# A change to a kernel

A Trainium2 kernel in raw Bass. Each change is traced through the code before it is run; then its result is given, and at the end why.

## The inputs

From the reference program:

~~~python
D_MODEL = 1024
BATCH = 1
SEQ = 512
DEPTH = 1
CHUNK = 64
EPS = 1e-6
POOL_WINDOWS = (2, 4, 8, 16)
POOL_WIDTH = D_MODEL
POOL_GROUP = POOL_WIDTH // len(POOL_WINDOWS)
LRU_WIDTH = D_MODEL
LRU_BLOCKS = 16
LRU_BLOCK = LRU_WIDTH // LRU_BLOCKS
CONV_WIDTH = 4
LRU_C = 8.0
SB_HEADS = 8
SB_HEAD_DIM = 128
SB_WIDTH = SB_HEADS * SB_HEAD_DIM
Q_BLOCK = 128
N_BRANCH = 3
IN_COLS = POOL_WIDTH + LRU_WIDTH + 3 * SB_WIDTH + N_BRANCH * D_MODEL
D_FF = ((8 * D_MODEL + 3 * 256 - 1) // (3 * 256)) * 256
DEPTH_2 = 2
HEAD_DIM = 64
MOBA_HEADS = 8
MOBA_BLOCK = 256
MOBA_TOPK = 3
MOBA_QCHUNK = 16
DIFF_HEADS = 4
DIFF_HEAD_DIM = 64
DIL_HEADS = 8
DIL_CONFIGS = ((128, 1), (512, 4), (2048, 16))
DIL_BLOCK = 128
MLA_HEADS = 4
MLA_Q_RANK = 256
MLA_KV_RANK = 128
MLA_NOPE_DIM = 128
MLA_ROPE_DIM = 64
MLA_V_DIM = 128
ROPE_THETA = 10000.0
REL_BUCKETS = 32
REL_MAX_DIST = 1024
N_BIAS_HEADS = MOBA_HEADS + DIFF_HEADS + DIL_HEADS
D_FF_2 = 2816
CONV_WIDTH_2 = 3
NEG = -1e30
def setup_inputs(seed=0):
    out = dict(first_inputs(seed))
    for name, value in second_inputs(seed + 1).items():
        if name != "x":
            out[name + "_2"] = value
    return out
def setup_inputs(seed=0):
    import zlib
    import numpy as np
    out = dict(_drawn_inputs(seed))
    spreads = {}
    factors = {'norm_mix': 3.035,
     'b_gate': 8.0,
     'b_rg': 8.0,
     'b_ig': 8.0,
     'q_norm': 8.0,
     'k_norm': 8.0,
     'norm_ffn': 3.776,
     'even_norm1_2': 4.173,
     'diff_subln_2': 5.131,
     'odd_norm1_2': 8.0,
     'mla_q_norm_2': 8.0,
     'mla_kv_norm_2': 8.0,
     'ffn_norm_2': 3.43,
     'ffn_conv_b_2': 4.972}
    for name, (base, spread) in spreads.items():
        noise = np.random.default_rng([zlib.crc32(name.encode()), seed]).standard_normal(out[name].shape)
        drawn = base * np.exp(spread * noise) if base else spread * noise
        out[name] = __import__('jax').numpy.asarray(drawn.astype(out[name].dtype))
    for name, factor in factors.items():
        out[name] = (out[name] * factor).astype(out[name].dtype)
    return out
~~~

## The kernel

This version passes the check below. Parts that the changes do not touch are left out, as marked.

~~~python
from contextlib import ExitStack
import math
import numpy as np
import concourse.bass as bass
from concourse import mybir
F32 = mybir.dt.float32
F32R = mybir.dt.float32r
ALU = mybir.AluOpType
ACT = mybir.ActivationFunctionType
AX = mybir.AxisListType
P = 128
S = 512
D = 1024
KT = D // P
NB = S // P
# ... lines 16 to 19 left out
CHUNK = KT * 2 * P
DOWN = HALF * P
NEG = -1e30
# ... lines 23 to 26 left out
PIECES = 4
# ... lines 28 to 50 left out
MOBA, DIL, MLA = 8, 16, 24
HEADS = MOBA // 2
# ... lines 53 to 56 left out
def turn_at(g):
    return g // 2 if g < MOBA else g - HEADS
def result_at(g):
    return g // 2 if g < MLA else MLA // 2 + g - MLA
def paired(g):
    return MOBA <= g < MLA
SPARE = {}
for _use in ([("mq", t) for t in range(4)] + [("eturn", 0), ("mq", 4), ("mq", 5), ("eturn", 1), ("mq", 6), ("mq", 7)]
# ... lines 65 to 72 stand in the diff
HEAD_SCORES = (0, 1, 3)
NONE = (None, 0, ())
SLOTS = [("rot", 0, ()), ("uq", 4, (0,)), ("uq", 4, (1,)), NONE]
SLOTS += [("uq", 5, (0,)), ("uq", 5, (1,)), ("rot", 1, ()), NONE]
SLOTS += [("oturn", 0, ()), ("uq", 0, (0,)), ("uq", 0, (1,)), ("rot", 2, ())]
# ... lines 78 to 84 stand in the diff
COLS = {}
_at = 0
for _name, _k in [("norm_mix", 8), ("b_gate", 24), ("pool_scale", 8), ("conv_w", 32), ("conv_b", 8), ("b_rg", 8),
                  ("b_ig", 8), ("lru_lambda", 8), ("qk_norm", 16), ("norm_ffn", 8), ("even_norm", 8),
                  ("odd_norm", 8), ("mla_q_norm", 2), ("mla_kv_norm", 1), ("ffn_norm", 16), ("final", 8),
# ... lines 90 to 93 left out
NCOL = _at
def program(nc, wmain, wdown, xin, cols_in, mats_in, rg_in, rope_in, onehot_in, add_in, rel_in, lam_in, out, table):
# ... lines 96 to 110 left out
    cols = place("columns", [P, NCOL])
# ... lines 112 to 117 left out
    gs = place("gate_scaled", [P, 2, S])
# ... lines 119 to 123 left out
    def over(name, shape, tile, dt=F32):
        return place(name, shape, dt, at=arena + int(tile * T))
# ... lines 126 to 130 left out
    yl = over("y_low", [P, KT, S], 0, F32R)
    merged = over("merged", [P, KT, S], 8)
    sq = over("squares", [P, 8, S], 24)
    sp = over("softplus", [P, 2, 3, S], 32)
    wz = over("sb_weights", [P, 3, S], 38)
    sph = over("softplus_high", [P, 2, 3, S], 24, F32R)
    spl = over("softplus_low", [P, 2, 3, S], 32, F32R)
    exact = over("matrices_r", [P, 4, P], 43, F32R)
# ... lines 139 to 146 stand in the diff
    ii = over("i_gate", [P, 2, S], 36)
    tanh = over("tanh", [P, 2, S], 38)
    hl = over("lru_low", [P, KT, S], 24, F32R)
    hh = over("lru_high", [P, KT, S], 32, F32R)
    pu = over("pool_u", [P, 2, 16 + S], 40)
    pa = over("pool_a", [P, 2, 16 + S], 40 + 2 * (16 + S) / S)
    yt = over("y_tokens", [P, NB, D], 24)
    tq = over("probs", [P, NB, S], 32)
# ... lines 155 to 168 left out
    YT = {("eout", 0): 4, ("eout", 1): 0, ("oout", 0): 0, ("oout", 1): 4}
# ... lines 170 to 193 left out
    with ExitStack() as ctx:
        names = {}
        def sem(name):
            if name not in names:
                names[name] = ctx.enter_context(nc.semaphore(name))
            return names[name]
        bank = [ctx.enter_context(nc.psum_tensor(f"bank{b}", [P, S], F32)) for b in range(8)]
# ... lines 201 to 215 left out
        def repeat(eng, rounds, steps=None, per=0):
# ... lines 217 to 219 left out
            first = steps.n if steps else 0
# ... lines 221 to 227 left out
        def col(name, k, n=1):
            if type(k) is int:
                return cols[:, COLS[name] + k:COLS[name] + k + n]
            return cols[:, bass.ds(k + COLS[name], n)]
# ... lines 232 to 235 left out
        def spare_bank(use):
            return bank[SPARE_BANK[use]][:, :]
        def spare_read(use):
            return sem(f"spare_read_{SPARE[use] % 2}")
        def spare_free(eng, *uses):
            for use in uses:
                eng.wait_ge(spare_read(use), SPARE[use] // 2 + 1)
# ... lines 243 to 246 left out
        def probs(g, b):
            n = (b + 1) * P
            if g < MOBA and g % 2:
                return (rope[:, 1, 3 * P:4 * P], gs[:, 0, 0:n], rope[:, 1, 0:n], rope[:, 0, :])[b]
            return tq[:, b, 0:n]
        def turned(g, b):
            if paired(g) and g % 2 == 0:
                return yt[:, b, 0:(b + 1) * P]
# ... lines 255 to 260 stand in the diff
            return qs[:, g % 2, :]
        def stacks(g):
            u = g % 2
            if MOBA - 2 <= g < MOBA:
                return ytr[:, u, 0:S], ytr[:, 2 + u, 0:S], qkr[:, 3 + 4 * u, :]
            swapped = (tmpa_r if g >= DIL else gs_r)[:, 1, :] if u == 0 else tmpa_r[:, 0, :]
            return qs_r[:, u, :], gs_r[:, 0, :] if g >= MLA else tmpb_r[:, u, :], swapped
# ... lines 268 to 279 left out
        def bias(g):
# ... lines 281 to 285 left out
        def _(sp_):
# ... lines 287 to 300 left out
            first, second = slice(0, CHUNK // 2), slice(CHUNK // 2, CHUNK)
            def load_x(n):
                sp_.dma_start(xT[:, 2 * n:2 * n + 2, :], xin[:, 2 * n:2 * n + 2, :]).then_inc(x_landed[n], 16)
            sp_.dma_start(raw[:, 0, first], wmain[0, :, first]).then_inc(begin_landed[0], 16)
            sp_.dma_start(cols[:, :], cols_in).then_inc(cols_landed, 16)
# ... lines 306 to 310 left out
            sp_.dma_start(raw[:, 1, first], wmain[1, :, first]).then_inc(begin_landed[1], 16)
# ... lines 312 to 325 left out
        def _(pe):
# ... lines 327 to 447 left out
            def last_column(chunk0, x, ready, read):
# ... lines 449 to 461 left out
                def spread(h):
# ... lines 463 to 475 left out
                half(1, 1, slice(4, HALF), start=False).then_inc(sem(ready), 1)
                sums(1)
                spread(1)
            def scores(g, b):
# ... lines 480 to 482 left out
                if b == 0:
                    if g < FIRST:
                        pe.wait_ge(sem("q_staged"), g + 1)
                    else:
                        pe.wait_ge(sem("k_low"), min(g, MLA) - FIRST + 1)
# ... lines 488 to 496 left out
                target = score_bank(g, b)
# ... lines 498 to 519 left out
            def values(g, b):
                kind, m, u = UNITS[g]
                if paired(g) and u == 0:
                    return
                v = turn_at(g)
                pe.wait_ge(sem("pt_odd" if b % 2 else "pt_even"), 2 * v + b // 2 + 1)
                if b == 0 and result_at(g):
                    pe.wait_ge(sem("y_read"), result_at(g))
                if paired(g):
                    for k in range(b + 1):
                        for j, turned in enumerate((yt, pts)):
                            at = 64 * j
                            last = pe.matmul(bank[6][at:at + 64, b * P:(b + 1) * P], vt[:, k, m * P + at:m * P + at + 64],
                                             turned[:, b % (2 if j else NB), k * P:(k + 1) * P], start=k == 0, stop=k == b,
                                             tile_position=(0, at))
                    last.then_inc(sem("pv_done"), 1)
                    return
                dh, c = {"diff": (P, m * P + 4 * P), "mla": (P, (4 + 2 * m + u) * P)}[kind]
                for k in range(b + 1):
                    last = pe.matmul(bank[6][:, b * dh:(b + 1) * dh], pts[:, b % 2, k * P:(k + 1) * P],
                                     vt[:, k, c:c + dh], start=k == 0, stop=k == b)
                last.then_inc(sem("pv_done"), 1)
# ... lines 542 to 544 left out
            def head_turn(h):
                target = spare(("eturn", h))
                pe.wait_ge(sem("y_token"), 4 * h + 4)
                turn(target, 4 + h).then_inc(sem("spare_ready"), 1)
# ... lines 549 to 573 left out
            def attend(first, end, values_read=None):
                if values_read:
                    for b in range(NB):
                        if b != 2:
                            pe.wait_ge(sem(values_read[0]), values_read[1] + b + 1)
                        scores(first, b)
                        if b == 1:
                            fill(first, 0)
                for g in range(first, end):
                    for b in range(NB):
                        transposes(g, b)
                        if g + 1 < end:
# ... lines 586 to 594 stand in the diff
                return spare_bank(use)
            def factors(target, n):
                pe.wait_ge(sem("rd_ready"), n + 1)
                for b in range(NB):
                    last = pe.transpose(target[:, b * P:(b + 1) * P], gs[:, n // HEADS, b * P:(b + 1) * P], ident)
                return last
            def turn(target, t):
                for b in range(NB):
                    last = pe.transpose(target[:, b * P:(b + 1) * P], yt[:, b, t * P:(t + 1) * P], ident)
                return last
            def moba_product(t, k):
                target = spare(("mq", t)) if k == 0 else spare_bank(("mq", t))
# ... lines 607 to 610 left out
                if k == KT - 1:
                    last.then_inc(sem("spare_ready"), 1)
# ... lines 613 to 621 left out
            def first_half(name, t, k):
# ... lines 623 to 625 left out
                if k == 3:
                    last.then_inc(sem("spare_ready"), 1)
            def rotate(n):
                pe.wait_ge(sem("roped"), (2, 5, 7)[n])
                pe.matmul(spare(("rot", n)), small_rot, sines[:, n - 1, :] if n else pts[:, 1, :], start=True, stop=True)\
                  .then_inc(sem("spare_ready"), 1)
            def mla_query(j, k):
# ... lines 633 to 637 left out
                if k:
                    last.then_inc(sem("spare_ready"), 1)
            def mla_key(j):
                if j == 0:
                    chunk(0, BASE["mla"] + 1)
                products(spare(("uk", j)), weights(1, j, 1), [(ch[2], cl[2])]).then_inc(sem("spare_ready"), 1)
            def mla_value(b):
                tokens = slice(b * P, (b + 1) * P)
                products(spare(("uv", b)), [(ch[2][:, tokens], cl[2][:, tokens])],
                         [(wh[:, 1, 4 * P:8 * P], wl[:, 1, 4 * P:8 * P])]).then_inc(sem("spare_ready"), 1)
            def token_turn(n):
                factors(spare(("oturn", n)), HEADS + n).then_inc(sem("spare_ready"), 1)
            def fill(g, b):
                if g == MOBA:
                    moba_product(7, 4 + b)
                elif g == 9 and b < 3:
                    if b != 1:
# ... lines 655 to 664 stand in the diff
                    if kind == "rot":
                        rotate(n)
                    elif kind == "uq":
                        for k in ks:
                            mla_query(n, k)
                    elif kind == "oturn":
                        token_turn(n)
                    elif kind == "uk":
# ... lines 673 to 681 left out
            def project_out(name, ready, read, units):
                first = YT[name, 1]
                pe.wait_ge(sem("s_read"), 4 * units)
                for h in range(4):
# ... lines 686 to 690 left out
                    if name == "oout":
                        pe.wait_ge(sem("y_read"), result_at(units) - (3 - h))
                        turn(bank[TURN_BANK[h]], first + h).then_inc(sem("turned"), 1)
                    elif h == 3:
                        factors(spare(("eturn", 7)), 3).then_inc(sem("spare_ready"), 1)
# ... lines 696 to 833 left out
                if t < 2:
                    pe.wait_ge(sem("w_ready"), 21)
                else:
                    pe.wait_ge(sem("lru_conv"), 3 * (t - 2) + 3)
                column("lru", t, t % 2, mixed, "nl_ready" if t == 0 else None)
# ... lines 839 to 845 stand in the diff
                    pe.wait_ge(sem("g2x_read"), 8)
# ... lines 847 to 855 stand in the diff
                else:
                    pe.wait_ge(sem("merged"), t - 1)
                column("g2y", t, 4 + t % 2, branch, "yl0_ready" if t == 0 else None)
            sb_gate(0)
            sb_scores(1)
# ... lines 861 to 879 left out
            for t in range(KT):
                if t < 2:
                    pe.wait_ge(sem("lru_conv"), 3 * KT)
                elif t < 4:
                    pe.wait_ge(sem("lru_sigmoid"), 2 * 6 + 2)
# ... lines 885 to 899 left out
            for n, (kind, m) in enumerate(MIX):
# ... lines 901 to 905 left out
                for t in (2 * m, 2 * m + 1):
# ... lines 907 to 913 left out
                    else:
                        if u >= 2:
                            pe.wait_ge(sem("prod_ready"), u - 1)
                        else:
                            pe.wait_ge(sem("lru_sigmoid"), 2 * KT)
# ... lines 919 to 929 left out
            feature_major("eqk", 4, acts(xh, xl), "eqk_ready", "eqk_read", [], ("xl_ready", KT * 2), norm=2,
                          first=2)
# ... lines 932 to 938 left out
            feature_major("oqk", 6, acts(xh, xl), "oqk_ready", "oqk_read", [], ("xl_ready", KT * 4), norm=4,
                          first=2)
# ... lines 941 to 954 left out
        def _(pool):
            def low(i, n, c, width=S, pieces=range(PIECES)):
# ... lines 957 to 973 left out
            def query(g):
                kind, n, u = UNITS[g]
                half = slice(64 * u, 64 * u + 64)
                if g >= MOBA:
                    pool.wait_ge(sem("s_ready"), 4 * (g - 1) if g > MOBA + 1 else 24)
# ... lines 979 to 985 left out
                if g >= MOBA:
                    pool.wait_ge(sem("s_read"), 4 * (g - 1) if g > MOBA else 24)
# ... lines 988 to 995 left out
            def key_low(g):
                natural, other = halves(g)
                target, source = stacks(g)[1], stack_sources(g)[1]
# ... lines 999 to 1023 left out
            for c in range(2):
                for p in range(PIECES):
                    part = slice(p * S, (p + 1) * S)
                    pool.wait_ge(sem("begin_high") if p < 2 else high_ready, c + 1)
                    pool.tensor_tensor(wl[:, c, part], raw[:, c, part], wh[:, c, part].bitcast(F32), ALU.subtract)\
                        .then_inc(low_ready, 1)
            stage("qk", 8)
            pool.wait_ge(table_ready, 1)
# ... lines 1032 to 1039 stand in the diff
            stage("eqk", 4)
            pool.wait_ge(table_stored, 16)
            begin(0, BASE["ev"] + 2, "eqk_read", 12, 10, 0)
            stage("ev", 4)
            pool.wait_ge(low_ready, PIECES * (BASE["ev"] + 6))
# ... lines 1045 to 1095 left out
        def _(act):
            step = Steps(act, sem("act_step"))
            def refill(c, n, i=0, width=CHUNK):
# ... lines 1099 to 1102 left out
                act.activation(wh[:, c, 0:width], raw[:, c, 0:width], ACT.Copy).then_inc(high_ready, 1)
# ... lines 1104 to 1132 left out
            def ffn(n, v, gain, g0):
# ... lines 1134 to 1136 left out
                for i in repeat(act, FT // 2):
                    for j in range(2):
# ... lines 1139 to 1141 left out
                        else:
                            k = (n - 1) * FT
                            act.activation(tmpa[:, j, :], gs[:, j, :], ACT.Identity,
                                           bias=col("ffn_b", i * 2 + (k + j)),
# ... lines 1146 to 1152 left out
                    for j in range(2):
                        act.wait_ge(sem("f_prod"), i * 2 + (n * (FT + 2) + j + 3))
                        act.activation(tile(ah, i * 2 + j), tmpb[:, j, :], ACT.Copy).then_inc(sem("f_high"), 1)
# ... lines 1156 to 1162 left out
            def last_deviations():
                act.preload_act_table(ACT.Sqrt)
                act.wait_ge(sem("square_added"), KT * 6 - 2)
                for h, tokens in enumerate(token_halves):
# ... lines 1167 to 1170 left out
                    act.activation(last_std[:, 2 * h:2 * h + 2], bank[3][:, 2 * h:2 * h + 2], ACT.Sqrt,
                                   bias=col("eps", 0), scale=1.0 / D).then_inc(sem("std_ready"), 1)
# ... lines 1173 to 1177 left out
            def stack_high(g, part):
                natural, _ = halves(g)
                n = UNITS[g][1]
                if part == 0:
                    if g < MOBA:
                        act.wait_ge(sem("s_ready"), 8 * (g // 2 - 1))
                    elif g < DIL:
                        spare_free(act, ("mq", 2 * n), ("mq", 2 * n + 1))
                        act.wait_ge(sem("s_ready"), max(4 * (g - 1), 24) if g > MOBA + 1 else 24)
# ... lines 1187 to 1192 left out
                target, source = stacks(g)[part], stack_sources(g)[part]
                act.activation(target[natural, :], source[natural, :], ACT.Copy).then_inc(sem("stack_high"), 1)
            def copy_even(g, b):
# ... lines 1196 to 1199 left out
                act.activation(turned(g, b), bank[4][:, 0:(b + 1) * P], ACT.Copy).then_inc(sem("pt_even"), 1)
            def spare_refill(use, c, n, second):
                part = slice(CHUNK // 2, CHUNK) if second else slice(0, CHUNK // 2)
                if not second:
                    if use:
                        act.wait_ge(sem("spare_ready"), SPARE[use] + 1)
# ... lines 1206 to 1209 left out
            def head_turn(h):
                act.wait_ge(sem("spare_ready"), SPARE["eturn", h] + 1)
# ... lines 1212 to 1259 left out
            def diff_scales(h):
# ... lines 1261 to 1266 left out
                act.activation(d, d, ACT.Ln, bias=col("eps", 0), scale=1.0 / P).then_inc(sem("diff_scale"), 1)
                act.wait_ge(sem("diff_scale"), 2 * h + 1)
                act.activation(d, d, ACT.Exp, scale=-0.5).then_inc(sem("diff_scale"), 1)
            def diff_normed(h):
                act.wait_ge(sem("diff_scale"), 2 * h + 2)
                for q in range(NB):
                    y = yt[:, q, (4 + h) * P:(5 + h) * P]
                    act.activation(y, y, ACT.Copy, scale=dss[:, 4 * h + q:4 * h + q + 1]).then_inc(sem("y_token"), 1)
            def refilled(g, second):
# ... lines 1276 to 1283 left out
                elif g == 23:
                    spare_refill(("uv", 3), 1, BASE["mla"] + 3, second)
                elif g == 27:
                    spare_refill(("oout", 3), 0, BASE["oout"] + 2, second)
            def turn_high(name, half, t, source):
                act.activation(YS[name, half][0][t], source, ACT.Copy,
                               scale=col("subln" if name == "eout" else "one_scale", YT[name, half] + t))\
                   .then_inc(sem("turn_high"), 1)
# ... lines 1292 to 1297 stand in the diff
            def token_turn(n):
                act.wait_ge(sem("y_read"), result_at(DIL) + n + 1)
                turn_high("oout", 0, n, spare_bank(("oturn", n)))
# ... lines 1301 to 1317 stand in the diff
                        mla_copy(("uv", n), vt[:, n, S:2 * S])
            def project_out(name, ready, read, v, gain, g0):
                if name == "eout":
                    pair_turn(3)
                else:
# ... lines 1323 to 1333 left out
            def begin(c):
                act.wait_ge(begin_landed[c], 16)
                act.activation(wh[:, c, 0:CHUNK // 2], raw[:, c, 0:CHUNK // 2], ACT.Copy).then_inc(sem("begin_high"), 1)
# ... lines 1337 to 1364 left out
            act.activation(exact[:, :, :], mats[:, 1:5, :], ACT.Copy).then_inc(sem("exact_ready"), 1)
            for t in range(16):
# ... lines 1367 to 1369 left out
                if t == 8:
                    act.wait_ge(sem("lambda_sums"), 2)
                    act.activation(t1, col("lru_lambda", 0, 8), ACT.Abs).then_inc(sem("lambda_abs"), 1)
# ... lines 1373 to 1379 left out
            def normed(t):
                act.wait_ge(sem("nx_ready"), t + 1)
                act.activation(xh[:, t, :], tmpa[:, t % 2, :], ACT.Copy).then_inc(sem("nh_ready"), 1)
            def softplus(h):
# ... lines 1384 to 1391 left out
                for j, (w, z) in enumerate(tiles):
                    act.wait_ge(sem("sp_chain"), at + j + 4)
                    act.activation(w, w, ACT.Ln, bias=1.0).then_inc(sem("ln_ready"), 1)
            n0 = BASE["v"] + 2
            for i in range(2):
                act.wait_ge(sem("v_ready"), 5 * i + 1)
                refill(0, n0 + 2 * i)
                if i == 0:
                    act.wait_ge(sem("qk_var"), 1)
                    act.activation(gs[:, 0, :], gs[:, 0, :], ACT.Sqrt).then_inc(sem("qk_std"), 1)
# ... lines 1402 to 1419 left out
            def sb_output(h):
                act.wait_ge(sem("sy_ready"), h + 1)
                act.activation(qk[:, h, :], bank[6][:, :], ACT.Copy).then_inc(sem("sy_read"), 1)
# ... lines 1423 to 1439 left out
            for t in range(KT):
                act.activation(yh[:, t, :], qk[:, t, :], ACT.Copy).then_inc(sem("yh0_ready"), 1)
            def lru_base(t):
                act.wait_ge(sem("tile"), TILE["lru", t])
                if t >= 2:
                    act.wait_ge(sem("lru_ix"), t - 1)
                act.activation(xc[:, t % 2, :], bank[t % 2][:, :], ACT.Identity, bias=col("conv_b", t),
                               scale=col("conv_w", 24 + t)).then_inc(sem("lru_base"), 1)
            def lru_sigmoids(t):
                act.wait_ge(sem("lru_gate"), t + 1)
# ... lines 1450 to 1457 stand in the diff
                    lru_base(t)
                mix_refill(MIX.index(("lru", m)))
                act.preload_act_table(ACT.Sigmoid)
                for t in pair:
                    act.wait_ge(sem("g2x_read"), t + 1)
                    act.activation(merged[:, t, :], merged[:, t, :], ACT.Sigmoid, bias=col("b_gate", 16 + t))\
# ... lines 1464 to 1466 left out
                for t in pair:
                    act.wait_ge(sem("lru_sigmoid"), 2 * t + 2)
                    act.activation(tanh[:, t % 2, :], rr[:, t % 2, :], ACT.Tanh, scale=decay8[:, t:t + 1])                       .then_inc(sem("lru_tanh"), 1)
                for t in pair:
                    act.wait_ge(sem("lru_tanh"), t + 1)
                    act.activation(rr[:, t % 2, :], rr[:, t % 2, :], ACT.Exp, scale=ndecay8[:, t:t + 1])                       .then_inc(sem("lru_a"), 1)
# ... lines 1473 to 1476 left out
            for t in range(KT + 1):
                if t < KT:
# ... lines 1479 to 1483 left out
                    act.activation(pu[:, t % 2, 16:16 + S], bank[t % 4][:, :], ACT.Copy).then_inc(sem("pool_read"), 1)
# ... lines 1485 to 1488 left out
                if t:
                    act.wait_ge(sem("p_ready_value"), t)
                    act.activation(yh[:, t - 1, :], tmpb[:, (t - 1) % 2, :], ACT.Copy).then_inc(sem("p_high"), 1)
            act.preload_act_table(ACT.Sigmoid)
            for n, (kind, m) in enumerate(MIX):
# ... lines 1494 to 1504 left out
                if kind[2:] == "x":
# ... lines 1506 to 1508 left out
                    for j in range(2):
                        act.wait_ge(sem("tile"), TILE[kind, 2 * m + j])
                        act.activation((gs if m % 2 else tmpa)[:, j, :], bank[4 + j][:, :], ACT.Sigmoid,
                                       bias=col("b_gate", 8 * b + 2 * m + j)).then_inc(sem("gate_ready"), 1)
                for t in (2 * m, 2 * m + 1):
                    if kind == "g0y":
                        act.wait_ge(sem("lru_h"), KT)
                        act.activation(hh[:, t, :], hs[:, t, :], ACT.Copy).then_inc(sem("hh_ready"), 1)
                    if kind == "g1y":
                        act.wait_ge(sem("merged"), 2 * KT + t + 1)
                        act.activation(yh[:, t, :], merged[:, t, :], ACT.Copy).then_inc(sem("yh1_ready"), 1)
# ... lines 1520 to 1543 left out
            for t in range(3):
                act.wait_ge(sem("c_normed"), t + 1)
                act.activation(ch[t], qk[:, 8 + t, :], ACT.Copy).then_inc(sem("ch_ready"), 1)
# ... lines 1547 to 1552 left out
        def _(dve):
            step = Steps(dve, sem("dve_step"))
# ... lines 1555 to 1676 left out
            def stack_low(g, part):
                natural, other = halves(g)
                target, source = stacks(g)[part], stack_sources(g)[part]
# ... lines 1680 to 1702 left out
            def normalised(g):
                kind, n, u = UNITS[g]
                if paired(g):
                    dve.wait_ge(sem("p_ready"), score_at(g, 3) + 1)
                    step(dve.reciprocal(rd[:, u, :], rs[:, u, :]))
                    if u:
                        if MOBA + 1 < g < DIL:
                            dve.wait_ge(sem("spare_ready"), SPARE["eturn", g // 2 - 1] + 1)
                        elif g > DIL + 1:
                            dve.wait_ge(sem("spare_ready"), SPARE["oturn", (g - DIL) // 2 - 1] + 1)
# ... lines 1713 to 1716 left out
                dve.wait_ge(sem("pv_done"), 4 * result_at(g) + 4)
                step(dve.reciprocal(rd[:, u, :], rs[:, u, :]))
                c = (4 + 2 * n + u) * P
                dve.tensor_tensor(yt[:, :, c:c + P], blocks(bank[6][:, :]),
                                  rd[:, u, :].unsqueeze(2).to_broadcast([P, NB, P]), ALU.mult)\
# ... lines 1722 to 1728 stand in the diff
                turn_low("eout", 1, n, spare_bank(("eturn", HEADS + n)), HEADS + n + 1, spare_read(("eturn", HEADS + n)))
            def head_turn(h):
                turn_low("eout", 0, h, spare_bank(("eturn", h)), h + 1, spare_read(("eturn", h)))
            def token_turn(n):
                turn_low("oout", 0, n, spare_bank(("oturn", n)), 8 + n + 1, spare_read(("oturn", n)))
            def attend_heads():
                for b in range(NB):
# ... lines 1736 to 1775 left out
            def moba_copy(t):
                target = t // 2 + 4 * (t % 2)
                dve.wait_ge(sem("spare_ready"), SPARE["mq", t] + 1)
                dve.scalar_tensor_tensor(qk[:, target, :], spare_bank(("mq", t)), col("even_scale", target), rstd[:, :],
                                         ALU.mult, ALU.mult).then_inc(spare_read(("mq", t)), 1)
            def turn_low(name, half, t, source, high, read):
                dve.wait_ge(sem("turn_high"), high)
# ... lines 1783 to 1785 left out
            def half_added(name, t):
                dve.wait_ge(sem("spare_ready"), SPARE[name, t] + 1)
# ... lines 1788 to 1794 left out
            def query_parts(n):
                use = ("uq", 3 + n)
                dve.wait_ge(sem("spare_ready"), SPARE[use] + 1)
# ... lines 1798 to 1802 left out
                dve.sem_inc(spare_read(use), 1)
            def rotated(n):
                x, use = qk[:, 11 + n, :], ("rot", n)
                dve.wait_ge(sem("spare_ready"), SPARE[use] + 1)
                dve.tensor_tensor(x, x, spare_bank(use), ALU.add).then_inc(spare_read(use), 1)
                spare_free(dve, use)
                dve.sem_inc(sem("roped"), 1)
            def spare_out(g, b):
                if (g, b) == (MOBA, 3):
                    moba_copy(7)
                elif g == 9 and b % 2:
                    head_turn(2 + b // 2)
                elif 10 <= g < DIL:
# ... lines 1816 to 1822 stand in the diff
                elif DIL <= g < MLA:
# ... lines 1824 to 1833 stand in the diff
                        query_parts(n - 3)
                elif (g, b) == (MLA, 0):
                    dve.wait_ge(sem("spare_ready"), SPARE["oturn", 3] + 1)
                    pair_normalised(result_at(DIL) + 3, spare_bank(("oturn", 3)))
                elif (g, b) == (MLA, 1):
                    token_turn(3)
                elif g > MLA or g == MLA and b > 1:
# ... lines 1841 to 1843 left out
            def project_out(name, ready, read, v, gain, g0, high):
                if name == "eout":
                    dve.wait_ge(sem("spare_ready"), SPARE["eturn", 7] + 1)
                    pair_normalised(result_at(DIL) - 1, spare_bank(("eturn", 7)))
                    pair_turn(3)
                else:
                    for h in range(4):
                        turn_low(name, 1, h, bank[TURN_BANK[h]][:, :], high + h + 1, sem("turn_read"))
# ... lines 1852 to 1856 left out
                dve.scalar_tensor_tensor(xl[:, t, :], xT[:, t, :], col("norm_mix", t), xh[:, t, :].bitcast(F32),
                                         ALU.mult, ALU.subtract).then_inc(sem("xl_ready"), 1)
# ... lines 1859 to 1906 left out
            rows = ident.rearrange("p (j r) -> p r j", j=4)
# ... lines 1908 to 1930 left out
                dve.scalar_tensor_tensor(tmpa[:, t % 2, :], xT[:, t, :], col("norm_mix", t), rstd[:, :], ALU.mult,
                                         ALU.mult).then_inc(sem("nx_ready"), 1)
# ... lines 1933 to 1938 left out
            def softplus(h):
# ... lines 1940 to 1952 left out
                for x, high, low in zip(*parts):
                    dve.tensor_tensor(low, x, high.bitcast(F32), ALU.subtract).then_inc(sem("sp_ready"), 1)
# ... lines 1955 to 1976 left out
                    dve.scalar_tensor_tensor(x[:, k:S], bank[t % 2][:, 0:S - k], col("conv_w", 8 * (3 - k) + t),
                                             x[:, k:S], ALU.mult, ALU.add).then_inc(sem("lru_conv"), 1)
# ... lines 1979 to 1984 left out
            for m in range(4):
# ... lines 1986 to 1989 left out
                for t in pair:
                    dve.wait_ge(sem("lru_sigmoid"), 2 * t + 2)
                    x = ii[:, t % 2, :]
                    dve.tensor_tensor(x, x, xc[:, t % 2, :], ALU.mult).then_inc(sem("lru_ix"), 1)
# ... lines 1994 to 2035 left out
                        dve.scalar_tensor_tensor(yl[:, t, :], bank[t % 4][:, :], col("pool_scale", t),
                                                 yh[:, t, :].bitcast(F32), ALU.mult, ALU.subtract)\
# ... lines 2038 to 2111 left out
def _columns(v):
    return np.asarray(v).reshape(-1, P).T
# ... lines 2114 to 2118 left out
def _constants():
# ... lines 2120 to 2126 left out
    mats = np.stack([np.ones((P, P)), np.eye(P), -(p[:, None] >= p[None, :]).astype(np.float32),
                     -np.ones((P, P)), np.where(upper > 0, 0.0, NEG), upper, rot, np.tile((p == 15) | (p == 31), (P, 1))], axis=1).astype(np.float32)
# ... lines 2129 to 2136 left out
    add = np.stack([causal] * 12 + [dilated] * 8 + [causal]).astype(np.float32)
# ... lines 2138 to 2141 left out
def _layout(x, norm_mix, w_in, b_gate, w_pool, pool_scale, conv_w, conv_b, w_rg, b_rg, w_ig, b_ig, lru_lambda,
# ... lines 2143 to 2148 left out
    gate = [wi[:, 5 * D + b * D:5 * D + (b + 1) * D] for b in range(3)]
    ffn = lambda l: _pairs(ffn_w_in_2[l][:, FF:], ffn_w_in_2[l][:, :FF])
    uq = mla_w_uq_2[0].reshape(2 * P, 4, 192)
    uq = np.concatenate([uq[:, :, :P].reshape(2 * P, -1), uq[:, :, P:].reshape(2 * P, -1)], axis=1)
# ... lines 2153 to 2161 left out
    main = (_chunks(wi[:, 2 * D:4 * D]) + _halves(wi[:, 4 * D:5 * D]) + [pieces[kind][m] for kind, m in MIX]
            + _chunks(w_out[0]) + _pairs(w_ffn_gate[0], w_ffn_up[0])
            + _chunks(ev[:, 1536:2560]) + _halves(ev[:, 1024:1536]) + _halves(ev[:, 2560:3072])
            + [_chunk(np.concatenate([ev[:, c:c + P], ev[:, S + c:S + c + P]], axis=1)) for c in range(0, S, P)]
            + _rows(even_w_out_2[0], (1, 0)) + ffn(0)
            + _chunks(od[:, 0:1024]) + _chunks(od[:, 1536:1792]) + _chunks(ckv) + _halves(od[:, 1024:1536])
            + [_chunk(uq), _chunk(ukv)] + _rows(odd_w_out_2[0], (0, 1)) + ffn(1))
    assert len(main) == MAIN, (len(main), MAIN)
    downs = _downs(w_ffn_down[0]) + _downs(ffn_w_out_2[0]) + _downs(ffn_w_out_2[1])
# ... lines 2171 to 2177 stand in the diff
    cols += [one] * 4 + [_columns(diff_subln_2)] * 4
    cols += [one] * 16 + ([eighth] * 4 + [one] * 4) * 2 + [eighth] * 4 + [one] * 8
    low_row = (np.arange(P) % 32 >= 16).astype(np.float32)[:, None]
# ... lines 2181 to 2191 stand in the diff
        "wmain": np.stack(main), "wdown": np.stack(downs),
        "x": np.ascontiguousarray(x[0].T.reshape(KT, P, S).transpose(1, 0, 2)),
        "cols": cols, "mats": np.ascontiguousarray(mats), "rg": rg, "rope": np.ascontiguousarray(rope),
        "onehot": onehot, "add": add, "rel": rel,
        "lam": np.ascontiguousarray(np.broadcast_to(diff_lambda_2[0][None], (P, 4, 64))),
# ... lines 2197 to 2209 left out
~~~

## The check

Each version is built for the chip and then run in the instruction-level simulator with its race detector on. The run must end, and the outputs must be finite and agree with the reference within bounds. A version can fail by a data race, a semaphore race, a deadlock, NaN or inf, wrong values, a read of memory that it has not written, or a refusal by the build. The simulator fills memory that was never written with NaN and refuses most reads of bytes that still belong to an earlier tile.

## Change 1, to the kernel above

~~~diff
--- before.py
+++ after.py
@@ -65,8 +65,8 @@
              + [("eturn", 2), ("eturn", 3), ("eout", 0), ("eturn", 4), ("eout", 1), ("eout", 2), ("eturn", 5), ("eout", 3)]
              + [("eout", 4), ("eturn", 6), ("eout", 5), ("eturn", 7)]
              + [("rot", 0), ("uq", 4), ("uq", 5), ("rot", 1), ("oturn", 0), ("uq", 0), ("rot", 2), ("uq", 1), ("uq", 2)]
-             + [("oturn", 1), ("uq", 3)] + [("uk", j) for j in range(4)] + [("uv", 0), ("uv", 1), ("oturn", 2)]
-             + [("uv", 2), ("uv", 3), ("oturn", 3)] + [("oout", t) for t in range(6)]):
+             + [("oturn", 1), ("uq", 3)] + [("uk", j) for j in range(4)] + [("uv", 0), ("oturn", 2)]
+             + [("uv", 1), ("uv", 2), ("uv", 3), ("oturn", 3)] + [("oout", t) for t in range(6)]):
     SPARE[_use] = len(SPARE)
 SPARE_BANK = {use: (7, 2)[n % 2] for use, n in SPARE.items()}
 SCORES = ((0, 0), (1, 0), (0, P), (3, 0))
@@ -78,7 +78,7 @@
 SLOTS += [("uq", j, (k,)) for j in (1, 2) for k in range(2)]
 SLOTS += [("oturn", 1, ()), ("uq", 3, (0,)), ("uq", 3, (1,)), ("uk", 0, ())]
 SLOTS += [("uk", 1, ()), ("uk", 2, ()), ("uk", 3, ()), ("uv", 0, ())]
-SLOTS += [("uv", 1, ()), ("oturn", 2, ()), ("uv", 2, ()), ("uv", 3, ())]
+SLOTS += [("oturn", 2, ()), ("uv", 1, ()), ("uv", 2, ()), ("uv", 3, ())]
 SLOTS += [NONE] * 4
 TURN_BANK = (3, 0, 1, 6)
 OUT_BANK = (7, 2, 3, 0, 1, 6, 4, 5)
@@ -139,8 +139,7 @@
     ident_r, negtri_r, negones_r, negmask_r = (exact[:, j, :] for j in range(4))
     qkrstd = over("qk_rstd_parts", [P, S], 40, F32R)
     both = over("both_parts", [P, 16], 42.25, F32R)
-    rga = over("r_blocks", [P, KT, P], 30)
-    rgb = over("i_blocks", [P, KT, P], 41)
+    gate_blocks = over("gate_blocks", [P, KT, P], 30)
     hs = over("lru_states", [P, KT, S], 24)
     xc = over("conv_out", [P, 2, S], 32)
     rr = over("r_gate_decay", [P, 2, S], 34)
@@ -255,6 +254,8 @@
             return pts[:, b % 2, 0:(b + 1) * P]
         def copy_after(g, b):
             return 4 * result_at(g) + b - (3 if paired(g) and g % 2 == 0 else 1)
+        def late(g):
+            return paired(g) and g % 2 == 1 and g + 1 not in (DIL, MLA)
         def staged(g):
             if g < MOBA and g // 2 % 2:
                 return yt[:, g % 2, 0:S]
@@ -586,9 +587,12 @@
                             scores(g + 1, b)
                         if not values_read or (g, b) != (first, 0):
                             fill(g, b)
+                        if late(g - 1) and b == 1:
+                            values(g - 1, NB - 1)
                         if b:
                             values(g, b - 1)
-                    values(g, NB - 1)
+                    if not late(g):
+                        values(g, NB - 1)
             def spare(use):
                 if SPARE[use] > 1:
                     pe.wait_ge(spare_read(use), SPARE[use] // 2)
@@ -655,10 +659,10 @@
                         head_turn(2 + b // 2)
                 elif g < DIL:
                     at = 4 * (g - 9) + b - 3
-                    if g % 2 == 0 and b == 3:
-                        factors(spare(("eturn", g // 2 - 1)), g // 2 - 5).then_inc(sem("spare_ready"), 1)
                     if at < 24:
                         first_half("eout", at // 4, at % 4)
+                    if g % 2 == 0 and b == 2:
+                        factors(spare(("eturn", g // 2 - 1)), g // 2 - 5).then_inc(sem("spare_ready"), 1)
                 elif g < MLA:
                     at = 4 * (g - DIL) + b
                     kind, n, ks = SLOTS[at]
@@ -839,7 +843,7 @@
             def lru_gates(t):
                 pe.wait_ge(sem("lru_conv"), 3 * t + 3)
                 if t == 0:
-                    pe.wait_ge(sem("rg_landed"), 2 * 16)
+                    pe.wait_ge(sem("rg_landed"), 16)
                     pe.wait_ge(sem("w_ready"), 24)
                 elif t == 1:
                     pe.wait_ge(sem("sy_read"), 8)
@@ -847,9 +851,11 @@
                 else:
                     pe.wait_ge(sem("lru_sigmoid"), 2 * (t - 2) + 2)
                 first = 2 + 4 * (t % 2)
-                pe.matmul(bank[first][:, :], rga[:, t, :], xc[:, t % 2, :], start=True, stop=True)
-                pe.matmul(bank[first + 1][:, :], rgb[:, t, :], xc[:, t % 2, :], start=True,
-                          stop=True).then_inc(sem("lru_gate"), 1)
+                for j in range(2):
+                    rows = slice(64 * j, 64 * j + 64)
+                    last = pe.matmul(bank[first + j][:, :], gate_blocks[rows, t, :], xc[rows, t % 2, :], start=True,
+                                     stop=True, tile_position=(64 * j, 0))
+                last.then_inc(sem("lru_gate"), 1)
             def sb_branch(t):
                 if t < 2:
                     pe.wait_ge(sem("w_ready"), 24)
@@ -1032,8 +1038,7 @@
             pool.dma_start(table[:, :], tt[:, :]).then_inc(table_stored, 16)
             stage("v", 4)
             pool.wait_ge(sem("qk_normed"), 16)
-            pool.dma_start(rga[:, :, :], rg_in[:, 0:KT, :]).then_inc(sem("rg_landed"), 16)
-            pool.dma_start(rgb[:, :, :], rg_in[:, KT:2 * KT, :]).then_inc(sem("rg_landed"), 16)
+            pool.dma_start(gate_blocks[:, :, :], rg_in).then_inc(sem("rg_landed"), 16)
             for name in ("mix", "out", "ffn0"):
                 stage(name, COUNT[name])
             stage("down0", 16)
@@ -1292,6 +1297,9 @@
             def mla_copy(use, target, **kw):
                 act.wait_ge(sem("spare_ready"), SPARE[use] + 1)
                 act.activation(target, spare_bank(use), ACT.Copy, **kw).then_inc(spare_read(use), 1)
+            def spread_copy(use, j):
+                act.wait_ge(sem("spare_ready"), SPARE[use] + 1)
+                act.activation(gs[:, j, :], spare_bank(use), ACT.Copy).then_inc(sem("spread_copied"), 1)
             def pair_turn(n):
                 act.wait_ge(sem("y_read"), HEADS + n + 1)
                 turn_high("eout", 1, n, spare_bank(("eturn", HEADS + n)))
@@ -1301,17 +1309,22 @@
             def spare_out(g, b):
                 if g == 9 and b in (0, 2):
                     head_turn(2 + b // 2)
-                elif MOBA < g < DIL and g % 2 == 0 and b == 3:
-                    pair_turn(g // 2 - 5)
+                elif MOBA < g < DIL and g % 2 == 0 and b >= 2:
+                    if b == 2:
+                        spread_copy(("eturn", g // 2 - 1), 0)
+                    else:
+                        pair_turn(g // 2 - 5)
                 elif (g, b) == (MLA, 0):
                     token_turn(3)
                 elif DIL <= g < MLA:
                     at = 4 * (g - DIL) + b
                     kind, n, ks = SLOTS[at]
+                    if at and SLOTS[at - 1][0] == "oturn":
+                        token_turn(SLOTS[at - 1][1])
                     if kind == "uq" and n < 4 and 1 in ks:
                         mla_copy(("uq", n), mla_qk[:, n, :], scale=192 ** -0.5)
                     elif kind == "oturn":
-                        token_turn(n)
+                        spread_copy(("oturn", n), 1)
                     elif kind == "uk":
                         mla_copy(("uk", n), mla_qk[:, 4 + n, :])
                     elif kind == "uv":
@@ -1450,8 +1463,12 @@
                 if t >= 2:
                     act.wait_ge(sem("lru_h"), t - 1)
                 first = 2 + 4 * (t % 2)
-                act.activation(rr[:, t % 2, :], bank[first][:, :], ACT.Sigmoid, bias=col("b_rg", t))                   .then_inc(sem("lru_sigmoid"), 1)
-                act.activation(ii[:, t % 2, :], bank[first + 1][:, :], ACT.Sigmoid, bias=col("b_ig", t))                   .then_inc(sem("lru_sigmoid"), 1)
+                low, high = slice(0, 64), slice(64, P)
+                for gate, bias, places in ((rr, col("b_rg", t), ((low, low, 0), (high, high, 1))),
+                                           (ii, col("b_ig", t), ((low, high, 0), (high, low, 1)))):
+                    for to, at, j in places:
+                        last = act.activation(gate[to, t % 2, :], bank[first + j][at, :], ACT.Sigmoid, bias=bias[at, :])
+                    last.then_inc(sem("lru_sigmoid"), 1)
             for m in range(4):
                 pair = (2 * m, 2 * m + 1)
                 for t in pair:
@@ -1722,7 +1739,10 @@
                    .then_inc(sem("y_read"), 1)
             def pair_normalised(r, target):
                 spread = gs[:, r // HEADS - 1, :]
-                step(dve.tensor_copy(spread, target))
+                if r % HEADS == HEADS - 1:
+                    step(dve.tensor_copy(spread, target))
+                else:
+                    dve.wait_ge(sem("spread_copied"), r - HEADS - r // (2 * HEADS) + 1)
                 dve.wait_ge(sem("pv_done"), 4 * r + 4)
                 dve.tensor_tensor(target, bank[6][:, :], spread, ALU.mult).then_inc(sem("y_read"), 1)
             def pair_turn(n):
@@ -1816,7 +1836,6 @@
                     if b == 2:
                         half_added("eout", g - 10)
                     if g % 2 == 0 and b == 3:
-                        dve.wait_ge(sem("spare_ready"), SPARE["eturn", g // 2 - 1] + 1)
                         pair_normalised(g // 2 - 1, spare_bank(("eturn", g // 2 - 1)))
                     if g % 2 and b == 0 and g > 10:
                         pair_turn(g // 2 - 5)
@@ -1824,10 +1843,10 @@
                     at = 4 * (g - DIL) + b
                     kind, n, ks = SLOTS[at]
                     if at and SLOTS[at - 1][0] == "oturn":
-                        token_turn(SLOTS[at - 1][1])
-                    if kind == "oturn":
-                        dve.wait_ge(sem("spare_ready"), SPARE["oturn", n] + 1)
+                        n = SLOTS[at - 1][1]
                         pair_normalised(result_at(DIL) + n, spare_bank(("oturn", n)))
+                    if at > 1 and SLOTS[at - 2][0] == "oturn":
+                        token_turn(SLOTS[at - 2][1])
                     if kind == "rot":
                         rotated(n)
                     elif kind == "uq" and n >= 4 and 1 in ks:
@@ -2171,7 +2190,7 @@
     mats, rope, onehot, add, edge = _constants()
     one = np.ones((P, 1), np.float32)
     eighth = 0.125 * one
-    cols = [_columns(v) for v in (norm_mix, b_gate, pool_scale, conv_w, conv_b, b_rg, b_ig, lru_lambda)]
+    cols = [_columns(v) for v in (norm_mix, b_gate, pool_scale, conv_w, conv_b, b_rg, np.asarray(b_ig).reshape(KT, 2, 64)[:, ::-1], lru_lambda)]
     cols += [_columns(q_norm)] * 8 + [_columns(k_norm)] * 8
     cols += [_columns(v) for v in (norm_ffn, even_norm1_2, odd_norm1_2, mla_q_norm_2, mla_kv_norm_2, ffn_norm_2,
                                    final_norm_2, ffn_conv_b_2, ffn_conv_w_2)]
@@ -2181,11 +2200,10 @@
     cols += [one] * 4 + [(1.0 - LAM_INIT) * one] * 4 + [edge, EPS * one, low_row, 1.0 - 2.0 * low_row]
     cols = np.ascontiguousarray(np.concatenate(cols, axis=1), dtype=np.float32)
     assert cols.shape == (P, NCOL), (cols.shape, NCOL)
-    rg = np.zeros((P, 16, P), np.float32)
-    for k, w in enumerate((w_rg[0], w_ig[0])):
-        for t in range(KT):
-            rg[0:64, 8 * k + t, 0:64] = w[2 * t]
-            rg[64:P, 8 * k + t, 64:P] = w[2 * t + 1]
+    rg = np.zeros((P, KT, P), np.float32)
+    for t in range(KT):
+        rg[0:64, t, 0:64], rg[0:64, t, 64:P] = w_rg[0][2 * t], w_ig[0][2 * t]
+        rg[64:P, t, 0:64], rg[64:P, t, 64:P] = w_ig[0][2 * t + 1], w_rg[0][2 * t + 1]
     rel = np.zeros((32, ROWS + 3), np.float32)
     rel[:, 0:20] = rel_bias_2
     return {
~~~

### Trace

**Step 1. Inventory, in diff order.**
- `SPARE`: `("oturn", 2)` moves ahead of `("uv", 1)`, which changes indices 38 and 39 and so banks 7 and 2.
- `SLOTS`: the same swap at slots 24 and 25.
- `rga` and `rgb` become one `gate_blocks` [P, KT, P] at tile 30.
- `late(g)` is new. `attend` moves `values(g-1, 3)` of such heads into the next head (`pv_done`, bank 6).
- PE `fill`: `factors` for even g moves from b==3 to b==2, now after `first_half`.
- `lru_gates`: two K=64 row-tile matmuls, and the `rg_landed` wait drops from 32 to 16.
- Pool: one DMA of `rg_in`.
- ACT: `spread_copy` writes `gs[:, j, :]` and increments `spread_copied`. `spare_out` calls it, and token turns move one slot later.
- ACT `lru_sigmoids`: four half-partition activations.
- DVE `pair_normalised`: copies only for r%4==3, otherwise it waits on `spread_copied`. Two `spare_ready` waits go, and the oturn work shifts a slot.
- Host: `b_ig` halves are swapped, and `rg` becomes [P, KT, P].

**Step 2. Spare indices.** By count: eout0=12, eturn4=13, eout1=14, eout2=15, eturn5=16, eout3=17, eout4=18, eturn6=19, eout5=20, eturn7=21, rot0=22, oturn0=26, rot2=28, oturn1=31, uk0=33, uk3=36, uv0=37, oturn2=38, uv1=39, uv2=40, uv3=41, oturn3=42. `spare_ready` counts uses in PE order, so that order must match. At (10,2), at=4·1+2-3=3: `first_half` finishes eout0 (count 13), then eturn4 (14). At (12,2), at=11: eout2 (16), then eturn5 (17). At (14,2), at=19: eout4 (19), then eturn6 (20). Slots 23 to 27 give uv0, oturn2, uv1, uv2, uv3, in index order. Every consumer's `SPARE[use] + 1` stays exact.

**Step 3. Can a bank wait now close a cycle?** eturn4 (bank 2) waits `spare_read_1` ≥ 6, whose sixth read is eturn3's, at DVE (9,3). eout2 begins at at=8, (11,3), after eturn4's read at DVE (11,0). The tightest new case is uv2 in PE fill(22,2), which waits `spare_read_0` ≥ 20, that is oturn2's read by DVE `token_turn(2)` at slot 26, also (22,2). That read needs ACT `turn_high` at slot 25, which needs `y_read` ≥ 11 from DVE slot 25. This in turn needs `spread_copied` ≥ 6 (ACT slot 24) and `pv_done` ≥ 44. The latter comes from `values(21, 3)`, issued by PE at (22,1) before fill(22,2). PE fill(22,1) is uv1, which waits only for uv0's ACT copy at slot 23. At slot 26 DVE waits for nothing of uv2, since kind "uv" belongs to ACT. PE has already issued `transposes(22,2)` and `scores(23,2)` before the fill. DVE's work ahead of `spare_out(22,2)` is in omitted lines, but no printed line makes it depend on anything PE issues after fill(22,2). No cycle is visible.

**Step 4. Late values.** `late` holds for 9, 11, 13, 17, 19, 21. It is false for 7 (not paired), 15 (g+1=DIL) and 23 (g+1=MLA), so splits of `attend` at 16 or 24 lose nothing. The calls are omitted. `values(9,3)` reads `yt[:, 3, ...]` and `pts[:, 1, ...]`. Could head 10 overwrite them first? `copy_after(10, b)` = 20+b-3: b=1 waits 18 and writes yt block 1, and b=3 waits 20, exactly `values(9,3)`. Head 11, b=1, writes pts[:,1] after 20+1-1=20. Does anything before (10,1) on PE need count 20? The copies of (10,0) and (10,1) need 17 and 18, both already issued. The count advances in the same order as before. Bank 6 is reused by `values(11,0)` after `y_read` ≥ 5, which comes from DVE (10,3), which itself waits `pv_done` ≥ 20. Closed by those waits.

**Step 5. `spread_copied` numbers.** ACT increments at g=10, 12, 14 with b==2, then at slots 8, 16, 24: six in total. The DVE wait is r-4-r//8+1: r=4,5,6 give 1,2,3, and r=8,9,10 give 4,5,6. r=7 and r=11 take the copy branch, and both callers (`project_out` and (MLA,0)) still wait on `spare_ready` beforehand.

**Step 6. `gs` and the spare bank across engines.** Factors read `gs[:, n//4]`. ACT writes the same half only after `spare_ready`, so after the transposes. j=0 for r 4..6 and j=1 for r 8..10 match `r // HEADS - 1`. DVE then overwrites the PSUM target only after `spread_copied`, hence after ACT's read, and PE's write is ordered through ACT. The removed DVE `spare_ready` waits are thus covered. DVE `normalised(11)` rewrites `gs[:,0]`. Its place is omitted, but it has to follow pair 4's normalisation already, and `factors` for pair 5 needs its `rd_ready`. ACT's next spread is behind that chain. Stacks use `gs_r[:,1]` for g<DIL, `tmpa_r` from DIL on, and `gs_r[:,0]` from MLA on: disjoint from the live spread.

**Step 7. The shadowed `n` on DVE.** `n = SLOTS[at - 1][1]` replaces n at slots 9, 17 and 25, whose kinds are uq0, uq3 and uv1. The tests that follow are `rot` or uq with n>=4. New n is 0, 1, 2, so neither branch opens, as with the original n. `token_turn` at slots 10, 18 and 26 waits `turn_high` 9, 10 and 11, produced by ACT at slots 9, 17 and 25. Bank reuse of oturn0 is rot2 at slot 11, and of oturn1 is uk0 at slot 19, both after the reads.

**Step 8. Gate arithmetic.** Matmul j=0 uses rows 0:64 with [w_rg[2t] | w_ig[2t]], so bank `first` holds r-low in 0:64 and i-low in 64:128. j=1 has [w_ig[2t+1] | w_rg[2t+1]], so bank `first+1` holds i-high below and r-high above. ACT's `rr` takes (low, low, 0) and (high, high, 1): right. `ii` takes (low from high, 0) and (high from low, 1): right. Its bias is read at `at`, and `reshape(KT, 2, 64)[:, ::-1]` places the low half's bias in partitions 64:128. The values agree.

**Step 9. Legality and order there.** The Trainium skill's PSUM page says two row tiles writing one bank at once collide. Here they write different banks. Row position 64j matches the operands' start partition, and column 0 the full-height output. Both operands stay fp32. Output and input of `ii` start at different partitions, each at 0 or 64, with 64 rows, and the bias matches the input. Does `last.then_inc` cover both halves? ScalarE is strict FIFO by the TensorE page, and PE matmuls complete in program order. `lru_sigmoid` still rises by 2 per tile. Consumers wait for 2t+2 and PE reuse for 2(t-2)+2, past all four reads.

**Step 10. `gate_blocks` memory.** 8·128·4 = 4096 bytes, tiles 30 and 31, the same place as `rga`. `hs[:,6]` covers blocks 0..3 and `hs[:,7]` blocks 4..7, as before, with each written after its gate. The DMA keeps the `qk_normed` wait and gives 16, which PE awaits. The host array has the same shape. The tensor declaration is omitted.

**Step 11. Weighing.** No fault follows from the printed lines. The riskiest new access is ACT writing `gs` while factors and DVE share it. It is closed by `act.wait_ge(sem("spare_ready"), SPARE[use] + 1)` and `dve.wait_ge(sem("spread_copied"), ...)`. The residual risk is the same-slot wait of uv2 on oturn2, together with the omitted DVE loop. The forecast is a pass.

Verdict before the run: it passes the check (chance of passing: 80 in 100).

### Result

The version passed the check. It also gave the right result on a Trainium2 chip.

## Why change 1 passed

A near version failed with a data race:

~~~text
PsumBankConflict: PSUM bank conflict (core 0): DVE READ(bank7) and the earlier PE WRITE(bank7) both use PSUM bank 7, partitions 0-31, and nothing orders them: the earlier instruction is PE instruction #5065 and engine DVE is only synchronized with PE instructions through #5062.
Prior Instruction I-5181 :  PE Matmult out=[dt.float32@bank7_set:[[512, 128], [1, 512]]] in=[dt.float32r@qk_r_100_set+5632:[[8192, 128], [1, 512]], dt.float32r@w_low_51_set+1536:[[4096, 128], [1, 128]]] start_tensor_calc=False stop_tensor_calc=True tile_size=(128, 128) tile_position=(0, 0)  update:S[spare_ready]++1
[cut]
~~~

From that version to this one:

~~~diff
--- before.py
+++ after.py
@@ -660,8 +660,8 @@
                 elif g < DIL:
                     at = 4 * (g - 9) + b - 3
+                    if at < 24:
+                        first_half("eout", at // 4, at % 4)
                     if g % 2 == 0 and b == 2:
                         factors(spare(("eturn", g // 2 - 1)), g // 2 - 5).then_inc(sem("spare_ready"), 1)
-                    if at < 24:
-                        first_half("eout", at // 4, at % 4)
                 elif g < MLA:
                     at = 4 * (g - DIL) + b
~~~

The easiest place to break was the moved `factors` call, because `spare_ready` is one counter shared by all uses and each consumer waits for `SPARE[use] + 1`. At (10,2) the passing PE code first runs `first_half("eout", at // 4, at % 4)` with `at` = 3. That finishes eout0 and raises the count to 13. Only then does `factors` finish eturn4 and raise it to 14. These match `SPARE` indices 12 and 13.

The near version called `factors` first, so eturn4 supplied count 13. DVE `half_added` for eout0 waits for exactly 13, so it could read bank 7 before eout0's last products. The message shows this: the PE write of bank 7 is #5065, it carries `S[spare_ready]++1` and reads `qk_r` and `w_low`, and DVE is ordered only through #5062. The pair is likely eout0, whose even index gives bank 7. eout4 at (14,2) has the same pattern, and eout2 at (12,2) has it on bank 2. The rule comes from the code (index equals increment order), with the message confirming the missing order.

The new ACT write to `gs` holds through `act.wait_ge(sem("spare_ready"), SPARE[use] + 1)` before it and DVE's `spread_copied` wait after it.

The trace in hindsight. The forecast was right. Step 2 decided it: it required that the order of increments "must match" the indices, and its counts 13/14, 16/17 and 19/20 at (10,2), (12,2) and (14,2) recount correctly. That is the fault of the near version. Step 3 rested on the left-out DVE attention loop for uv2 waiting on oturn2's read, and the completed run settles that doubt. Step 4 used `copy_after` without its printed wait, and step 6 assumed what `normalised(11)` writes; the clean race check bears both out on the simulator. The correct result on the chip agrees for the row-tiled gate matmuls, which write separate banks.

To carry over. When a producer is moved in a schedule where several uses share one counting semaphore and each consumer waits for its own index plus one, recount the increments in program order at every shared slot, including which of two calls in the same slot comes first.
